# A change to a kernel

A Trainium2 kernel in raw Bass. Each change is traced through the code before it is run; then its result is given, and at the end why.

## The inputs

From the reference program:

~~~python
D_MODEL = 1024
BATCH = 1
SEQ = 256
DEPTH = 2
N_MIXERS = 2
N_SELF_HEADS = 12
N_MEM_HEADS = 4
HEAD_DIM = 64
SELF_WIDTH = N_SELF_HEADS * HEAD_DIM
MEM_WIDTH = N_MEM_HEADS * HEAD_DIM
MIX_WIDTH = SELF_WIDTH + MEM_WIDTH
N_MEM = 256
D_FF = -(-8 * D_MODEL // (3 * 256)) * 256
FOX_Q_BLOCK = 128
MOBA_BLOCK = 256
MOBA_TOPK = 3
MOBA_Q_CHUNK = 32
N_FOX_LAYERS = (DEPTH + 1) // 2
N_MOBA_LAYERS = DEPTH // 2
FOX_PROJ = 3 * SELF_WIDTH + N_SELF_HEADS + MEM_WIDTH
MOBA_PROJ = 3 * SELF_WIDTH + MEM_WIDTH
NEG = -1e30
RMS_EPS = 1e-6
DEPTH_2 = 1
CHUNK = 64
Q_BLOCK = 128
EPS = 1e-6
MLA_HEADS = 8
QK_NOPE = 64
QK_ROPE = 32
QK_HEAD = QK_NOPE + QK_ROPE
V_HEAD = 64
Q_LORA = 256
KV_LORA = 128
ROPE_THETA = 10000.0
LRU_WIDTH = 1024
LRU_BLOCKS = 8
LRU_BW = LRU_WIDTH // LRU_BLOCKS
CONV_WIDTH = 4
LRU_C = 8.0
PEER_HEADS = 8
N_KEYS = 128
N_EXPERTS = N_KEYS * N_KEYS
PEER_DKEY = 256
PEER_HALF = PEER_DKEY // 2
PEER_TOPK = 16
TOKEN_BLOCK = 128
_drawn_inputs = setup_inputs
def setup_inputs(seed=0):
    out = dict(first_inputs(seed))
    for name, value in second_inputs(seed + 1).items():
        if name != "x":
            out[name + "_2"] = value
    return out
def setup_inputs(seed=0):
    import zlib
    import numpy as np
    out = dict(_drawn_inputs(seed))
    spreads = {}
    factors = {'norm_mix': 3.374,
     'norm_mem': 8.0,
     'b_ada_2': 2.693,
     'norm1_g_2': 8.0,
     'q_a_norm_g_2': 8.0,
     'kv_a_norm_g_2': 8.0,
     'q_norm_g_2': 8.0,
     'k_norm_g_2': 8.0,
     'conv_b_2': 5.206,
     'b_rg_2': 30.474,
     'b_ig_2': 21.498,
     'norm2_g_2': 44.634}
    for name, (base, spread) in spreads.items():
        noise = np.random.default_rng([zlib.crc32(name.encode()), seed]).standard_normal(out[name].shape)
        drawn = base * np.exp(spread * noise) if base else spread * noise
        out[name] = __import__('jax').numpy.asarray(drawn.astype(out[name].dtype))
    for name, factor in factors.items():
        out[name] = (out[name] * factor).astype(out[name].dtype)
    return out
~~~

## The kernel

This version passes the check below. Parts that the changes do not touch are left out, as marked.

~~~python
from contextlib import ExitStack
import numpy as np
import concourse.bass as bass
from concourse import mybir
P = 128
T = 256
NB = T // P
D = 1024
KC = D // P
FF = 2816
NF = FF // P
HEADS = 12
ITEMS = 32
DH = 64
QKH = 96
NOPE, ROPE = 64, 32
MH = 8
# ... lines 18 to 23 left out
EXPK = 16
# ... lines 25 to 29 left out
SLOTS = 8
# ... lines 31 to 33 left out
V_LAG = 6
NO_ROW = float(1 << 20)
NKEYS = 128
# ... lines 37 to 43 left out
ALU = mybir.AluOpType
# ... lines 45 to 51 stand in the diff
         ("q", 3, 1), ("k", 3, 1), ("q", 4, 1), ("k", 4, 1), ("v", 4, 0), ("v", 5, 0),
         ("q", 5, 1), ("k", 5, 1), ("wo", 0, 1), ("wo", 1, 1)) + tuple(("wo", c, 0) for c in range(2, KC))
FREE_STEPS = (5, 10, 11, 17)
# ... lines 55 to 61 stand in the diff
STARTING = 13
PROJ_UNITS = [33, 32]
LAYER_AT = [0, PROJ_UNITS[0] + 3 * NF]
FUSED_AT = [LAYER_AT[0] + 5, LAYER_AT[1] + 4]
def stream_order():
    order = []
    for layer in range(2):
        at, gate = LAYER_AT[layer], 1 - layer
# ... lines 70 to 92 left out
def group_steps():
    steps, at = [], 0
    for _, _, k in FUSED:
# ... lines 96 to 104 stand in the diff
LX_AT = LAT_AT + 3
# ... lines 106 to 116 left out
LX_TAKEN = sum(ACT_TILES) + 3
LATENT_TAKEN = LX_TAKEN + KC + 1 + 8
# ... lines 119 to 125 stand in the diff
                  ("norm_ffn1", 8), ("norm_final", 8), ("norm1", 8), ("norm2", 8), ("q_a", 2), ("kv_a", 1),
                  ("conv_w", 32), ("conv_b", 8), ("b_rg", 8), ("b_ig", 8), ("lam", 8), ("b_ada", 48),
                  ("b_f", 1)):
    COLS[_name] = _at
    _at += _n
N_COLS = _at
# ... lines 132 to 138 left out
def two_blocks(nc, wstream, x_t, mem_t, cols, const, head_gains, c_rows, positions, w_krope, w_uq, w_ukv,
               w_rg, w_ig, sub_keys, w_ada, expert_u, expert_v, out):
    with ExitStack() as ctx:
        def sb(name, shape, dt=F32):
            return ctx.enter_context(nc.sbuf_tensor(name, shape, dt))
# ... lines 144 to 149 left out
        X = sb("X", [P, KC, T])
        X2L, = beneath("x2_lo", [P, 1, KC, T])
        XN = sb("XN", [P, KC, T])
# ... lines 153 to 157 left out
        SQ = sb("SQ", [P, KC, T])
# ... lines 159 to 166 left out
        QT = attn[:, 0:2048].rearrange("p (c t) -> p c t", c=KC)
        KT = attn[:, 4096:6144].rearrange("p (c t) -> p c t", c=KC)
        V = attn[:, 6144:8192].rearrange("p (b e) -> p b e", b=NB)
# ... lines 170 to 178 left out
        XH, XL = beneath("x_split", [P, 2, KC, T])
# ... lines 180 to 198 left out
        latw = sb("latw", [P, 2 * MH * QKH + MH * 128])
        splits = early_splits
        con = sb("con", [P, N_CONST])
        col = sb("col", [P, N_COLS])
# ... lines 203 to 213 left out
        RS = sb("RS", [P, T])
# ... lines 215 to 223 stand in the diff
        nmax = sb("nmax", [P, 8])
        ssum = sb("ssum", [P, 8])
        rsum = sb("rsum", [P, 8])
        FY, FG, FT, FQ = (mid[:, a * T:(a + 1) * T] for a in range(16, 20))
# ... lines 228 to 240 left out
        QQ = [(ada if j < 8 else latw)[:, (j % 8) * T:(j % 8 + 1) * T] for j in range(16)]
        S = mid[:, 0:4096]
# ... lines 243 to 251 left out
        expert_uv = nc.dram_tensor("expert_uv", (NKEYS * NKEYS, 2 * D), F32).ap()
        UV = [t[:, 2 * D * s:2 * D * (s + 1)]
              for t, s in ((attn, 0), (attn, 2), (attn, 3), (late, 0), (late, 1), (attn, 1), (late, 2), (late, 3))]
# ... lines 255 to 260 stand in the diff
        small = tk[:, 1024:1536]
# ... lines 262 to 280 left out
        def colv(name, c=0):
            return col[:, COLS[name] + c:COLS[name] + c + 1]
        PS = ctx.enter_context(nc.psum_tensor("PS", [P, 8, 512], F32))
# ... lines 284 to 288 left out
        mh_ready, ml_ready = sem("mh_ready"), sem("ml_ready")
        xh_ready, xl_ready = sem("xh_ready"), sem("xl_ready")
# ... lines 291 to 293 left out
        row_set, scale_ready, fgate_ready = sem("row_set"), sem("scale_ready"), sem("fgate_ready")
        mem_landed = sem("mem_landed")
        cols_loaded, x_loaded, setup_loaded = sem("cols_loaded"), sem("x_loaded"), sem("setup_loaded")
        const_loaded = sem("const_loaded")
# ... lines 298 to 300 left out
        tile_for = {"act": sem("tile_for_act"), "vec": sem("tile_for_vec"), "res": sem("tile_for_residual"),
                    "std": sem("sum_for_std")}
        took = {"act": sem("act_took"), "vec": sem("vec_took"), "res": x_updated, "std": sem("std_ready")}
        residual_squared, summed = sem("residual_squared"), sem("summed")
        squared, normed, mem_normed = sem("squared"), sem("normed"), sem("mem_normed")
# ... lines 306 to 315 left out
        keys_loaded, scaled = sem("keys_loaded"), sem("scaled")
# ... lines 317 to 338 left out
        row_landed = [sem(f"row_landed{k}") for k in range(SLOTS)]
# ... lines 340 to 347 left out
            def due(s, k=1):
                awaited[s.name] = awaited.get(s.name, 0) + k
                return awaited[s.name]
            def one(s, k=1):
                made[s.name] = made.get(s.name, 0) + k
                return 1
            def own(s):
                return made[s.name]
# ... lines 356 to 375 left out
        group_at = group_steps()
# ... lines 377 to 393 left out
        def separate(rows):
            return rows // SLOTS * (SLOTS - len(JOINT)) + sum(k not in JOINT for k in range(rows % SLOTS))
# ... lines 396 to 401 stand in the diff
        def weighed_at(i):
            return [r for r in (i - SLOTS, i) if r >= 0 and joint(r) == (r == i)]
        def spread_at(i):
            return [r for r in (i, i + 1 - SLOTS) if r >= 0 and joint(r) == (r == i)]
# ... lines 406 to 418 left out
        def _(sp):
# ... lines 420 to 468 left out
        def _(gp):
# ... lines 470 to 504 left out
            gp.wait_ge(down_done, 2 * NF)
            for dst, src in ((wuq, w_uq), (wukv, w_ukv), (wrg[:], w_rg), (wig[:], w_ig)):
                gp.dma_start(dst, src).then_inc(latent_loaded, 16)
            join_rows(30)
# ... lines 509 to 515 stand in the diff
                    gp.wait_ge(joined_beside, 16 * (JOINS - paced[0]))
                    for j in range(UNDER_WAY):
                        gp.wait_ge(rows_joined[j], 16 * (paced[0] // UNDER_WAY + (j < paced[0] % UNDER_WAY)))
                    gp.wait_ge(idx_ready, 1)
                elif i == EXPK // 2 or k == 0:
                    gp.wait_ge(idx_ready, n + 2)
                if i in freed_by_query:
                    gp.wait_ge(query_made, freed_by_query[i])
                s = i % SLOTS
                at = bass.IndirectOffsetOnAxis(ap=idx[:, n % 3, k:k + 1], axis=0)
# ... lines 526 to 532 stand in the diff
                else:
                    if i >= SLOTS:
                        gp.wait_ge(dot_ready, i - SLOTS + 1)
                    gp.indirect_dma_start(UV[s][:, 0:D], None, expert_u, at).then_inc(row_landed[s], 16)
            def row_v(i):
                s = i % SLOTS
                if joint(i):
                    return
                gp.wait_ge(rows_picked, separate(i + 1))
                if i >= SLOTS:
                    gp.wait_ge(row_used, weighed_by[i - SLOTS])
                gp.indirect_dma_start(UV[s][:, D:2 * D], None, expert_v,
                                      bass.IndirectOffsetOnAxis(ap=idx_v[:, s:s + 1], axis=0),
# ... lines 546 to 552 stand in the diff
            due, one, own = counts()
            free = {}
            made = {"act": 0, "vec": 0, "res": 0, "std": 0}
            unit = [0]
            def begin(bank):
                if bank in free:
                    pe.wait_ge(*free[bank])
            def handed(bank, by):
                made[by] += 1
                free[bank] = (took[by], made[by])
                return 1
# ... lines 564 to 569 left out
            def tile_T(bank, by, src, waits=None):
                begin(bank)
                w = next_unit()
                for k in range(KC):
                    if waits is not None:
                        pe.wait_ge(waits, due(waits))
                    mm = pe.matmul(PS[:, bank, 0:T], w(k), src[:, k, :], start=(k == 0), stop=(k == KC - 1))
# ... lines 577 to 583 stand in the diff
                            pe.wait_ge(lo_waits, due(lo_waits))
                        mm = pe.matmul(out, hi_of(u)[:, k * P:(k + 1) * P], xl[:, k, :], start=False,
                                       stop=last and k == KC - 1)
                    return mm
                pe.wait_ge(hi_ready, u + 1 if i is None else i * RING + (u + 1))
                for k in range(KC):
                    if hi_waits is not None:
                        pe.wait_ge(hi_waits, due(hi_waits))
                    mm = pe.matmul(out, hi_of(u)[:, k * P:(k + 1) * P], xh[:, k, :], start=(k == 0), stop=False)
                    if k == 0:
# ... lines 594 to 607 stand in the diff
                begin(6)
                for b in range(NB):
                    mm = pe.matmul(PS[:, 6, 2 * b:2 * b + 2], rs[:, b * P:(b + 1) * P], first_row[:], start=True, stop=True)
                mm.then_inc(tile_for["act"], handed(6, "act"))
            def pair_half(bank, u, half, x):
                if half == 0:
                    begin(bank)
                xh, xl = x
# ... lines 616 to 635 left out
                mm.then_inc(tile_for["std"], handed(bank, "std"))
            def chunk_sum(bank, src=SQ, units=ones[:, 0:P], steps=KC - 1):
                pe.wait_ge(summed, due(summed, steps))
                begin(bank)
                pe.matmul(PS[:, bank, 0:T], units, src[:, 0, :], start=True, stop=True).then_inc(
                    tile_for["std"], handed(bank, "std"))
# ... lines 642 to 699 left out
            def attend(layer, now, before, earlier):
                if now is not None:
                    group_scores(layer, now)
                if earlier is not None:
                    group_values(layer, earlier)
                if before is not None:
                    group_turn(layer, before)
# ... lines 707 to 718 left out
            pair_taken = {}
            def first_block(layer):
                at, base = LAYER_AT[layer], group_base[layer]
# ... lines 722 to 732 stand in the diff
                pair_half(bank["vm", 1], at + 3, 1, mem)
# ... lines 734 to 768 stand in the diff
                    u, s = out_at + c, len(FUSED) - KC + c
                    begin(bank["wo", c])
# ... lines 771 to 774 left out
                    before, earlier = group_at[s], before
# ... lines 776 to 955 left out
            before, earlier = None, None
            for c in range(16):
# ... lines 958 to 968 left out
                before, earlier = now, before
# ... lines 970 to 984 left out
                    mm.then_inc(tile_for["vec"], handed(at, "vec"))
            for c in range(KC):
# ... lines 987 to 989 left out
                mm.then_inc(tile_for["vec"], handed(at, "vec"))
            for c in range(KC):
                at, u = bank["wo", c], WO2_AT + c
                begin(at)
# ... lines 994 to 1000 stand in the diff
                    for q in range(2):
                        j = 2 * h + q
# ... lines 1003 to 1011 stand in the diff
                else:
                    u = SPLIT_UNITS + j - SIDE
# ... lines 1014 to 1021 stand in the diff
                pe.wait_ge(query_landed[j // 2], 16 * 2)
                pe.wait_ge(shift_set, 1)
                for k in range(KC):
                    if j == 0 and b == 0:
                        pe.wait_ge(gained, due(gained))
                    x = (XU[:, k, 0, :], XU[:, k, 1, 0:P])[b] if j < 2 else XU[:, k, :, :]
                    n = (P + 1, P)[b] if j < 2 else 2 * P + 2
# ... lines 1029 to 1037 stand in the diff
                    for c in range(4):
                        mm = pe.transpose(PS[:, 4 + 2 * b + g, c * P:(c + 1) * P],
                                          XN[:, 4 * g + c, b * P:(b + 1) * P], ident)
                    mm.then_inc(h2_ready, 1)
            def weigh(i):
                for r in weighed_at(i):
                    weigh_row(r)
# ... lines 1045 to 1058 left out
            taken = early_query(1, 0)
# ... lines 1060 to 1063 left out
            taken = early_query(1, 1)
# ... lines 1065 to 1074 left out
            taken = early_query(5, 0)
# ... lines 1076 to 1079 left out
            def weigh_rows(first, last):
                with pe.Fori(0, (last - first) // SLOTS) as turn:
                    for m in range(SLOTS):
                        r = first + m if joint(m) else first + m - SLOTS
                        pe.wait_ge(v_landed[m], turn * 16 + 16 * (r // SLOTS + 1))
                        pe.wait_ge(diag_ready, turn * SLOTS + spread_by[r])
                        for g in range(2):
# ... lines 1087 to 1105 stand in the diff
                    q = NATURAL_AT.index(k)
# ... lines 1107 to 1120 left out
        def _(act):
            due, one, own = counts()
            act.dma_start(MEM[:], mem_t).then_inc(mem_landed, 16)
            act.dma_start(col[:], cols).then_inc(cols_loaded, 16)
            act.dma_start(ring[:, 0:D], wstream[0][:, 0:D]).then_inc(unit_landed[0], 16)
            act.dma_start(X[:], x_t).then_inc(x_loaded, 16)
            act.wait_ge(blank_set, 1)
            def squares(src, chunks=KC, updated=None, dst=SQ):
                for c in range(chunks):
# ... lines 1130 to 1137 stand in the diff
            def split_hi(u, i=None):
                if u >= SPLIT_UNITS:
                    return
                v = 16 * (u // RING + 1)
                act.wait_ge(unit_landed[u % RING], v if i is None else i * 16 + v)
                if u >= SPLITS and not fills_wait(u):
                    act.wait_ge(split_begun, u - 1 if i is None else i * RING + (u - 1))
                act.activation(hi_of(u), raw(u), ACT.Copy).then_inc(hi_ready, 1)
            def chunks_hi(dst, src, s, done, chunks=range(KC)):
                for c in chunks:
                    act.wait_ge(s, due(s))
                    act.activation(dst[:, c, :], src[:, c, :], ACT.Copy).then_inc(done, 1)
            def take(dst, src, func=ACT.Copy, **kw):
                act.wait_ge(tile_for["act"], due(tile_for["act"]))
                act.activation(dst, src, func, **kw).then_inc(took["act"], one(took["act"]))
# ... lines 1153 to 1175 left out
            def forget_gate():
                act.wait_ge(fgate_ready, 1)
                act.activation(FG[:], FY[:], ACT.Abs).then_inc(act_step, one(act_step))
                act.wait_ge(act_step, own(act_step))
                act.activation(FG[:], FG[:], ACT.Exp, scale=-1.0).then_inc(act_step, one(act_step))
                act.wait_ge(lam_ready, 1)
                act.activation(spl[:, 1, :], spl[:, 0, :], ACT.Exp, scale=-1.0).then_inc(act_step, one(act_step))
# ... lines 1183 to 1188 stand in the diff
                    return PS[:, bank[kind, c], 0:T]
                def value_tile(kind, c):
                    return PS[:, bank[kind, c], :].rearrange("p (b e) -> p b e", b=NB)
                def take_values(cols, src, q):
                    act.wait_ge(tile_for["act"], due(tile_for["act"]))
                    for b in range(NB):
                        ins = act.activation(V[:, b, cols], src[:, b, :], ACT.Copy, scale=token_scale[:, q, b:b + 1])
                    ins.then_inc(took["act"], one(took["act"]))
                def take_scale(q):
                    take(token_scale[:, q, :], PS[:, 6, 0:2 * NB].rearrange("p (b j) -> p b j", b=NB)[:, :, 0])
                    act.wait_ge(took["act"], own(took["act"]))
                if layer == 0:
                    split_hi(at + 5)
                    take_scale(0)
# ... lines 1203 to 1219 stand in the diff
                        group_exps(layer, before)
                    if earlier is not None:
                        group_turned(layer, earlier)
# ... lines 1223 to 1243 stand in the diff
                    if earliest is not None:
                        group_heads(layer, earliest)
                    group_turned(layer, earlier)
# ... lines 1247 to 1250 left out
                    before, earlier, earliest = group_at[len(FUSED) - KC + c], before, earlier
# ... lines 1252 to 1322 left out
            for c in range(KC):
                act.activation(XH[:, c, :], X[:, c, :], ACT.Copy, scale=colv("norm_mix0", c)).then_inc(xh_ready, 1)
            split_hi(4)
            for c in range(KC):
                act.activation(XN[:, c, :], X[:, c, :], ACT.Square).then_inc(residual_squared, 1)
            for layer in range(2):
# ... lines 1329 to 1335 stand in the diff
            act.wait_ge(gsf_set, 1)
            for c in range(KC):
                act.wait_ge(x_updated, due(x_updated))
                act.activation(XGH[:, c, 0:T], X[:, c, :], ACT.Copy, scale=gsf[:, c:c + 1]).then_inc(xh_ready, 1)
                if c % 2 == 0:
                    act.activation(SQ[:, c, :], X[:, c, :], ACT.Square).then_inc(squared, 1)
# ... lines 1342 to 1410 left out
            def decays(chunks):
                for c in chunks:
                    act.activation(TH[:, c, :], SQ[:, c, :], ACT.Tanh, scale=spl[:, 2, c:c + 1])
                    act.activation(SQ[:, c, :], SQ[:, c, :], ACT.Exp,
                                   scale=spl[:, 3, c:c + 1]).then_inc(decay_ready, one(decay_ready))
            before, earlier, earliest = None, None, None
            for c in range(16):
# ... lines 1418 to 1437 left out
                before, earlier, earliest = now, before, earlier
# ... lines 1439 to 1448 left out
            for c in range(KC):
                if c < KC - 1:
                    split_hi(WO2_AT + c + 3)
                act.wait_ge(x_updated, due(x_updated))
                act.activation(SQ[:, c, :], X[:, c, :], ACT.Square).then_inc(residual_squared, 1)
# ... lines 1454 to 1463 stand in the diff
                act.activation(gexp[:, par, 0:EXPK], best2[:, par, :], ACT.Exp, bias=gexp[:, par, 17:18],
                               accum_out=gexp[:, par, 16:17]).then_inc(gexp_ready, 1)
            def spread_weight(i):
                if SLOTS <= i < LAST_FROM:
                    act.wait_ge(row_used, weighed_by[i - SLOTS])
                act.wait_ge(w_ready, i + 1)
                act.activation(diagonal(i), ident, ACT.Copy,
                               scale=wts[:, i % 8:i % 8 + 1]).then_inc(diag_ready, 1)
# ... lines 1472 to 1491 left out
            for c in range(KC):
                act.wait_ge(scaled, c + 1)
                act.activation(XN[:, c, :], XN[:, c, :], ACT.Identity, bias=mod[:, 24 + c:25 + c]).then_inc(normed, 1)
            exp_best(0)
# ... lines 1496 to 1516 stand in the diff
                    if n == 8 and k - 1 in GATE_AT:
                        g = GATE_AT.index(k - 1)
                        take(G2[:, g * 512:(g + 1) * 512], PS[:, 4 + g, :])
# ... lines 1520 to 1524 left out
        def _(ve):
            due, one, own = counts()
            slopes = [2.0 ** (-8.0 * (h + 1) / HEADS) for h in range(HEADS)]
            def invert_rms(dst=RS, done=vec_step):
                ve.wait_ge(took["std"], due(took["std"]))
                ve.reciprocal(dst[:], dst[:]).then_inc(done, one(done))
                ve.wait_ge(done, own(done))
# ... lines 1532 to 1537 left out
            def add_squares(src):
                ve.wait_ge(residual_squared, due(residual_squared, KC))
                for n in (4, 2, 1):
                    ve.tensor_tensor(SQ[:, 0:n, :], src[:, 0:n, :], src[:, n:2 * n, :], ALU.add).then_inc(summed, one(summed))
                    ve.wait_ge(summed, own(summed))
                    src = SQ
            def gained_parts(dst, src, name, hi, ready, done):
                for c in range(KC):
                    ve.wait_ge(ready, due(ready))
                    ve.scalar_tensor_tensor(dst[:, c, :], src[:, c, :], colv(name, c), hi[:, c, :].bitcast(F32),
                                            ALU.mult, ALU.subtract).then_inc(done, one(done))
            def scale_norm(dst, src, gain, rs, done, chunks=range(KC)):
                for c in chunks:
                    ve.scalar_tensor_tensor(dst[:, c, :], src[:, c, :], gain[:, c:c + 1], rs[:],
                                                     ALU.mult, ALU.mult).then_inc(done, one(done))
# ... lines 1553 to 1557 left out
            def chunks_lo(dst, src, hi, ready, done, chunks=range(KC)):
                for c in chunks:
                    ve.wait_ge(ready, due(ready))
                    ve.tensor_tensor(dst[:, c, :], src[:, c, :], hi[:, c, :].bitcast(F32),
                                     ALU.subtract).then_inc(done, one(done))
            def gain(name):
                return col[:, COLS[name]:COLS[name] + 8]
# ... lines 1565 to 1604 left out
            def first_block(layer):
                at, bank = LAYER_AT[layer], banks[layer]
                def take_scaled(dst, tile, rs, scale=None):
                    ve.wait_ge(tile_for["vec"], due(tile_for["vec"]))
                    src = PS[:, bank[tile], 0:T]
                    if scale is None:
                        ins = ve.tensor_tensor(dst, src, rs[:], ALU.mult)
                    else:
                        ins = ve.scalar_tensor_tensor(dst, src, scale, rs[:], ALU.mult, ALU.mult)
# ... lines 1614 to 1651 stand in the diff
                        ve.wait_ge(vec_step, own(vec_step))
                        ve.tensor_tensor_scan(FT[:], ones, FY[:], 0.0, ALU.mult, ALU.add).then_inc(fcum_ready, one(fcum_ready))
                        ve.wait_ge(sp_ln, due(sp_ln))
                        ve.tensor_tensor(spl[:, 1, :], spl[:, 1, :], spl[:, 4, :], ALU.add).then_inc(vec_step, one(vec_step))
                        ve.wait_ge(vec_step, own(vec_step))
                        ve.tensor_scalar(spl[:, 2, :], spl[:, 1, :], LRU_C, None, ALU.mult).then_inc(vec_step, one(vec_step))
# ... lines 1658 to 1664 stand in the diff
                    if before is not None:
                        group_tops(layer, before)
                    if s:
                        split_lo(FUSED_AT[layer] + s + 1)
                    if before is not None:
# ... lines 1670 to 1676 stand in the diff
                        q = FREE_STEPS.index(s)
                        if layer == 0:
                            scale_norm(MN, MEM, gain("norm_mem1"), RM, mem_normed, range(2 * q, 2 * q + 2))
                        else:
                            trig(q // 2, q % 2)
                    before, earlier, earliest = group_at[s], before, earlier
                out_at = FUSED_AT[layer] + len(FUSED) - KC
                for c in range(HELD):
# ... lines 1685 to 1692 left out
                    before, earlier, earliest = group_at[len(FUSED) - KC + c], before, earlier
# ... lines 1694 to 1727 left out
            def feed_forward(layer):
# ... lines 1729 to 1823 left out
                for c in range(KC):
# ... lines 1825 to 1828 left out
                    ve.tensor_tensor(X[:, c, :], X[:, c, :], PS[:, 4 + c // 2, (c % 2) * T:(c % 2 + 1) * T],
                                              ALU.add).then_inc(x_updated, one(x_updated))
                    if layer and c % 2:
                        ve.wait_ge(x_updated, own(x_updated))
# ... lines 1833 to 1840 stand in the diff
                    ve.tensor_copy(hs8[:, 0, 0:NB], pos_i[:, :]).then_inc(vec_step, one(vec_step))
# ... lines 1842 to 1845 left out
                ve.tensor_scalar(ang[:, 6 + b, q * 16:q * 16 + 16], ang[:, b, q * 16:q * 16 + 16],
                                      float(np.float32(1 / (2 * np.pi))), 0.25 * q, ALU.mult, ALU.add).then_inc(vec_step, one(vec_step))
# ... lines 1848 to 2031 left out
                    ve.wait_ge(tile_for["vec"], due(tile_for["vec"]))
# ... lines 2033 to 2076 left out
                    ve.wait_ge(tile_for["vec"], due(tile_for["vec"]))
# ... lines 2078 to 2080 left out
                ve.wait_ge(tile_for["vec"], due(tile_for["vec"]))
# ... lines 2082 to 2322 left out
    for layer in range(2):
# ... lines 2324 to 2334 left out
        gate, up = _tiles(n["w_gate_up"][layer][:, :FF]), _tiles(n["w_gate_up"][layer][:, FF:])
# ... lines 2336 to 2404 left out
~~~

## The check

Each version is built for the chip and then run in the instruction-level simulator with its race detector on. The run must end, and the outputs must be finite and agree with the reference within bounds. A version can fail by a data race, a semaphore race, a deadlock, NaN or inf, wrong values, a read of memory that it has not written, or a refusal by the build. The simulator fills memory that was never written with NaN and refuses most reads of bytes that still belong to an earlier tile.

## Change 1, to the kernel above

~~~diff
--- before.py
+++ after.py
@@ -45,7 +45,7 @@
 ACT = mybir.ActivationFunctionType
 AXX = mybir.AxisListType.X
 LAYER_TILES = [21, 20]
-ACT_TILES = [6, 20]
+ACT_TILES = [6, 7]
 PAIRS = 4
 FUSED = (("qm", 0, 0), ("qm", 1, 1), ("q", 0, 1), ("k", 0, 1), ("v", 0, 1), ("v", 1, 0),
          ("q", 1, 1), ("k", 1, 1), ("q", 2, 1), ("k", 2, 1), ("v", 2, 0), ("v", 3, 0),
@@ -55,7 +55,7 @@
 PAIR_ORDER = (6, 7, 0, 1, 2, 3, 4, 5)
 HELD = 3
 EARLY = 6
-FQ_BANK = 1
+FQ_BANK = 6
 NORM_BANK = 3
 ROPE_BANK = 6
 WARM = 6
@@ -96,9 +96,20 @@
         steps.append(at if k else None)
         at += k
     return steps
-QUERY_AT = (2, 6)
 EARLY_ROWS = 4
-SCORES_AT = 8
+BOTH, FIRST, SECOND = range(0, 2), range(0, 1), range(1, 2)
+QUERIES = {n: ((2 * n + 6, FIRST, 4, 6), (2 * n + 7, FIRST, 8, 10)) for n in range(1, 5)}
+QUERIES[0] = ((6, FIRST, 6, None), (6, SECOND, 8, 10), (7, FIRST, 10, None), (7, SECOND, 12, 14))
+QUERIES[5] = ((8, SECOND, 1, 3), (9, SECOND, 3, 5), (10, SECOND, 8, 10), (11, SECOND, 10, 12))
+QUERIES[6] = ((12, SECOND, 2, 4), (13, SECOND, 5, 7))
+QUERIES[7] = ((14, SECOND, 1, 3), (15, SECOND, 3, 5))
+SCORES = {n: ((n + 3, FIRST, 12, 14),) for n in range(2, 5)}
+SCORES[0] = ()
+SCORES[1] = ((3, BOTH, 1, 3), (4, FIRST, 12, 14))
+SCORES[5] = ((4, SECOND, 6, 8), (5, SECOND, 13, 15))
+SCORES[6] = ((6, SECOND, 8, 10),)
+SCORES[7] = ((7, SECOND, 6, 8),)
+NATURAL_H2_AT = 10
 NATURAL_AT = (2, 4, 6, 8)
 GATE_AT = (10, 12)
 LAT_AT = sum(LAYER_TILES) + 2 * PAIRS + 2 * (KC + 3 * NF)
@@ -119,7 +130,7 @@
 RGIG_TAKEN = LATENT_TAKEN + KC + KC
 QUERIES_FROM = RGIG_TAKEN + 16 + 4
 SCORES_FROM = QUERIES_FROM + 3
-FINAL_TAKEN = SCORES_FROM + 8 * 3 + 4 + 2
+FINAL_TAKEN = SCORES_FROM + 8 * 3 + 4 * 3 + 4 + 2
 COLS = {}
 _at = 0
 for _name, _n in (("norm_mix0", 8), ("norm_mix1", 8), ("norm_mem0", 8), ("norm_mem1", 8), ("norm_ffn0", 8),
@@ -215,9 +226,9 @@
         RM = sb("RM", [P, T])
         mod = sb("mod", [P, 48])
         adat = sb("adat", [P, ADA_SLOTS])
-        spare = sb("spare", [P, 1])
+        spare = sb("spare", [P, 4])
         first_row = sb("first_row", [P, 2])
-        token_scale = sb("token_scale", [P, 2, NB])
+        token_scale = sb("token_scale", [P, 3, NB])
         blank = sb("blank", [P, P])
         gs1 = sb("gs1", [P, 8])
         gs2 = sb("gs2", [P, 8])
@@ -255,6 +266,7 @@
         apart = [k for k in range(SLOTS) if k not in JOINT]
         LAST = dict(zip(apart, [MEM[:, :, :].rearrange("p c t -> p (c t)"), X[:, :, :].rearrange("p c t -> p (c t)"),
                                 XN[:, :, :].rearrange("p c t -> p (c t)"), ada[:, :], latw[:, 0:2 * D]]))
+        FIRST_TURN = {7: latw[:, 0:2 * D]}
         tk = SQ[:, :, :].rearrange("p c t -> p (c t)")
         TK2, CAND, CAND2 = (tk[:, a * T:(a + 1) * T] for a in range(1, 4))
         CAND8 = CAND2[:, 0:64]
@@ -396,6 +408,8 @@
         def joint(i):
             return i % SLOTS in JOINT or i >= LAST_FROM
         def place(i):
+            if i in FIRST_TURN:
+                return FIRST_TURN[i]
             return LAST[i % SLOTS] if i >= LAST_FROM and i % SLOTS not in JOINT else UV[i % SLOTS]
         def diagonal(i):
             return (LAST_DIAG if i >= LAST_FROM else DIAG)[:, i % SLOTS, :]
@@ -509,7 +523,7 @@
             assert joined[0] == JOINS
             gp.wait_ge(split_begun, WA_AT)
             gp.dma_start(subk[:], sub_keys).then_inc(keys_loaded, 16)
-            freed_by_query = {5: 4, 6: 6, 7: 8}
+            freed_by_query = {5: 4, 6: 6, SLOTS + 7: 8}
             def row(i):
                 n, k = i // EXPK, i % EXPK
                 if i == 0:
@@ -526,7 +540,7 @@
                 if s in JOINT:
                     if i >= SLOTS:
                         gp.wait_ge(row_used, weighed_by[i - SLOTS])
-                    gp.indirect_dma_start(UV[s], None, expert_uv, at).then_inc(row_landed[s], 16)
+                    gp.indirect_dma_start(place(i), None, expert_uv, at).then_inc(row_landed[s], 16)
                 elif i >= LAST_FROM:
                     gp.wait_ge(dot_ready, i - SLOTS + 1)
                     gp.indirect_dma_start(LAST[s], None, expert_uv, at).then_inc(row_landed[s], 16)
@@ -546,7 +560,10 @@
                                       bounds_check=NKEYS * NKEYS - 1, oob_is_err=False).then_inc(v_landed[s], 16)
             for i in range(ROWS):
                 row(i)
-                if i >= V_LAG:
+                if i == SLOTS:
+                    for r in range(SLOTS + 1 - V_LAG):
+                        row_v(r)
+                elif i > SLOTS:
                     row_v(i - V_LAG)
         @block.tensor
         def _(pe):
@@ -577,7 +594,7 @@
                     if k == 0:
                         mm.then_inc(units_begun, 1)
                 mm.then_inc(tile_for[by], handed(bank, by))
-            def split_T(out, u, i, xh, xl, hi_waits=None, lo_waits=None, fine_first=False):
+            def split_T(out, u, i, xh, xl, hi_waits=None, lo_waits=None, fine_first=False, between=None):
                 def fine_activations(last):
                     for k in range(KC):
                         if lo_waits is not None:
@@ -594,14 +611,16 @@
                         mm.then_inc(split_begun, 1)
                 if fine_first:
                     fine_activations(False)
+                if between is not None:
+                    between()
                 pe.wait_ge(units_begun, u + 1 if i is None else i * RING + (u + 1))
                 for k in range(KC):
                     mm = pe.matmul(out, lo_of(u)[:, k * P:(k + 1) * P], xh[:, k, :], start=False,
                                    stop=fine_first and k == KC - 1)
                 return mm if fine_first else fine_activations(True)
-            def proj(bank, u, x, waits=(None, None), by="act", fine_first=False):
+            def proj(bank, u, x, waits=(None, None), by="act", fine_first=False, between=None):
                 begin(bank)
-                mm = split_T(PS[:, bank, 0:T], u, None, x[0], x[1], *waits, fine_first=fine_first)
+                mm = split_T(PS[:, bank, 0:T], u, None, x[0], x[1], *waits, fine_first=fine_first, between=between)
                 mm.then_inc(tile_for[by], handed(bank, by))
             def scale_by_token(q, rs):
                 pe.wait_ge(scale_ready, q + 1)
@@ -722,11 +741,9 @@
                 bank = banks[layer]
                 mem, x = (MEMH, MEML), (XH, XL)
                 taken = {}
-                scaled_by = "act" if layer else "vec"
-                proj(bank["km", 0], at, mem, (mh_ready, ml_ready), by=scaled_by, fine_first=layer == 0)
-                if layer:
-                    chunk_sum(NORM_BANK, steps=3)
-                proj(bank["km", 1], at + 1, mem, by=scaled_by)
+                memory_by = "act" if layer else "vec"
+                proj(bank["km", 0], at, mem, (mh_ready, ml_ready), by=memory_by, fine_first=layer == 0)
+                proj(bank["km", 1], at + 1, mem, by=memory_by)
                 pair_half(bank["vm", 1], at + 2, 0, mem)
                 if layer == 0:
                     scale_by_token(0, RM)
@@ -734,35 +751,34 @@
                 taken["vm", 1] = made["act"]
                 fresh = (xh_ready, xl_ready)
                 if layer == 0:
-                    proj(bank["gate", 0], at + 4, x, fresh, by=scaled_by, fine_first=True)
+                    proj(bank["gate", 0], at + 4, x, fresh, by="vec", fine_first=True)
                     fresh = (None, None)
                 before, earlier = None, None
-                if layer == 0:
-                    pe.wait_ge(const_loaded, 16)
                 for s, (kind, c, _) in enumerate(FUSED[:-KC]):
                     u = FUSED_AT[layer] + s
                     if kind == "v":
                         pair_half(bank["v", c | 1], u, c % 2, x)
                     else:
-                        proj(bank[kind, c], u, x, fresh, by=scaled_by, fine_first=layer == 0 and kind == "qm")
+                        product = (lambda: chunk_sum(7, SQ, start_units, 3)) if (layer, s) == (0, 0) else None
+                        proj(bank[kind, c], u, x, fresh, by="vec", fine_first=kind == "qm", between=product)
                         fresh = (None, None)
-                        if layer == 0 and s == 0:
-                            chunk_sum(7, SQ, start_units, 3)
-                    taken[kind, c] = made["act" if kind == "v" else scaled_by]
+                        if layer and s == 0:
+                            chunk_sum(7, steps=3)
+                    taken[kind, c] = made["act" if kind == "v" else "vec"]
                     if kind == "qm":
-                        pair_taken[layer, 6 + c] = ((scaled_by, taken[kind, c]), ("act", taken["vm", 1]))
+                        pair_taken[layer, 6 + c] = (("vec", taken[kind, c]), ("act", taken["vm", 1]))
                     for p in range(6):
                         if (kind, c) == (("v", p + 1) if p % 2 == 0 else ("k", p)):
-                            pair_taken[layer, p] = ((scaled_by, taken["k", p]), ("act", taken["v", p | 1]))
-                    if layer == 0 and (kind, c) == ("qm", 1):
-                        scale_by_token(1, RS)
-                    if layer == 0 and (kind, c) == ("v", 0):
+                            pair_taken[layer, p] = (("vec", taken["k", p]), ("act", taken["v", p | 1]))
+                    if (kind, c) == ("qm", 1):
+                        scale_by_token(layer + 1, RS)
+                    if layer == 0 and (kind, c) == ("q", 1):
                         pe.wait_ge(fcum_ready, due(fcum_ready))
-                        begin(FQ_BANK)
+                    attend(layer, group_at[s], before, earlier)
+                    if layer == 0 and (kind, c) == ("q", 1):
                         for b in range(NB):
                             mm = pe.transpose(PS[:, FQ_BANK, b * P:(b + 1) * P], FT[:, b * P:(b + 1) * P], ident)
                         mm.then_inc(tile_for["vec"], handed(FQ_BANK, "vec"))
-                    attend(layer, group_at[s], before, earlier)
                     before, earlier = group_at[s], before
                 out_at = FUSED_AT[layer] + len(FUSED) - KC
                 for c in range(HELD):
@@ -994,7 +1010,6 @@
                 mm = split_T(PS[:, at, 0:T], u, None, YH, YL, *((yh_ready, yl_ready) if c == 0 else (None, None)))
                 mm.then_inc(tile_for["res"], handed(at, "res"))
             unit[0] = SPLIT_UNITS
-            due(normed, 2 * KC)
             def key_scores(h, bank, blocks=range(NB)):
                 begin(bank)
                 for b in blocks:
@@ -1003,9 +1018,10 @@
                         mm = pe.matmul(PS[:, bank, b * T + q * NKEYS:b * T + (q + 1) * NKEYS],
                                        QQ[j][:, b * P:(b + 1) * P], subk[:, j, :], start=True, stop=True)
                 mm.then_inc(tile_for["act"], handed(bank, "act"))
-            def query(j):
+            def query(j, b, taken):
                 at = 2 + j % 2
-                begin(at)
+                if b == 0 or j >= 8:
+                    begin(at)
                 if j < SIDE:
                     pe.wait_ge(query_landed[j // 2], 16 * 2)
                     w = side[j]
@@ -1014,8 +1030,10 @@
                     pe.wait_ge(unit_landed[u % RING], 16 * (u // RING + 1))
                     w = raw(u)
                 for k in range(KC):
-                    mm = pe.matmul(PS[:, at, 0:T], w[:, k * P:(k + 1) * P], XN[:, k, :], start=(k == 0), stop=(k == KC - 1))
-                mm.then_inc(tile_for["act"], handed(at, "act"))
+                    mm = pe.matmul(PS[:, at, b * P:(b + 1) * P], w[:, k * P:(k + 1) * P], XN[:, k, b * P:(b + 1) * P],
+                                   start=(k == 0), stop=(k == KC - 1))
+                if taken:
+                    mm.then_inc(tile_for["act"], handed(at, "act"))
             def early_query(j, b):
                 at = early_bank(j, b)
                 begin(at)
@@ -1029,9 +1047,9 @@
                     mm = pe.matmul(PS[:, at, 0:n], side[j][:, k * P:(k + 1) * P], x, start=(k == 0), stop=(k == KC - 1))
                 mm.then_inc(query_made, handed(at, "act"))
                 return made["act"]
-            def scores_of(h):
+            def scores_of(h, blocks):
                 pe.wait_ge(took["act"], made["act"])
-                key_scores(h, 6 + h % 2)
+                key_scores(h, 6 + h % 2, blocks)
             def natural_h2(b):
                 for g in range(2):
                     begin(4 + 2 * b + g)
@@ -1087,19 +1105,18 @@
                             mm = pe.matmul(PS[:, 2 * (first // (8 * EXPK)) + g, :], DIAG[:, m, :],
                                            UV[m][:, D + g * 512:D + (g + 1) * 512], start=False, stop=False, skip_group_check=True)
                         mm.then_inc(row_used, 1)
-            for n in range(5):
+            for n in range(8):
                 for k in range(EXPK):
                     if n or k >= EARLY_ROWS:
                         weigh(n * EXPK + k)
-                    if k in QUERY_AT:
-                        query(2 * (n + 3) + QUERY_AT.index(k))
-                    if k == SCORES_AT:
-                        scores_of(n + 3)
-            weigh_rows(5 * EXPK, 6 * EXPK)
-            natural_h2(1)
-            weigh_rows(6 * EXPK, 8 * EXPK - SLOTS)
-            for i in range(8 * EXPK - SLOTS, 8 * EXPK):
-                weigh(i)
+                    for h, blocks, at, _ in SCORES[n]:
+                        if k == at:
+                            scores_of(h, blocks)
+                    for j, blocks, at, taken_at in QUERIES[n]:
+                        if k == at:
+                            query(j, blocks[0], taken_at is not None)
+                    if n == 7 and k == NATURAL_H2_AT:
+                        natural_h2(1)
             for k in range(EXPK):
                 weigh(8 * EXPK + k)
                 if k in NATURAL_AT:
@@ -1130,8 +1147,8 @@
                     if updated is not None:
                         act.wait_ge(updated, due(updated))
                     act.activation(dst[:, c, :], src[:, c, :], ACT.Square).then_inc(squared, 1)
-            def early_table(func):
-                act.activation(spare[:, 0:1], col[:, 0:1], func)
+            def early_table(func, place=0):
+                act.activation(spare[:, place:place + 1], col[:, 0:1], func)
             def std(bank, width, dst=RS):
                 act.wait_ge(tile_for["std"], due(tile_for["std"]))
                 act.activation(dst[:], PS[:, bank, 0:T], ACT.Sqrt, bias=EPS, scale=1.0 / width).then_inc(took["std"], 1)
@@ -1183,6 +1200,7 @@
                 act.wait_ge(act_step, own(act_step))
                 act.activation(FG[:], FG[:], ACT.Ln, bias=1.0).then_inc(fgate_logs, 1)
                 act.activation(spl[:, 1, :], spl[:, 1, :], ACT.Ln, bias=1.0).then_inc(sp_ln, 1)
+                early_table(ACT.Exp, 1)
             def first_block(layer):
                 at, bank = LAYER_AT[layer], banks[layer]
                 def tile(kind, c):
@@ -1203,17 +1221,20 @@
                     take_values(slice(768, D), value_tile("vm", 1), 0)
                     split_hi(at + 6)
                     std(7, D)
+                    early_table(ACT.Exp, 2)
                 else:
                     split_hi(at + 2)
                     take(KT[:, 6, :], tile("km", 0))
                     split_hi(at + 3)
-                    early_table(ACT.Sqrt)
-                    std(3, D)
+                    for c in range(KC):
+                        act.activation(SQ[:, c, :], X[:, c, :], ACT.Square).then_inc(residual_squared, 1)
                     take(KT[:, 7, :], tile("km", 1))
                     split_hi(at + 4)
-                    chunks_hi(XH, XN, normed, xh_ready)
+                    early_table(ACT.Sqrt)
+                    split_hi(at + 5)
                     take(V[:, :, 768:D], value_tile("vm", 1))
-                    split_hi(at + 5)
+                    std(7, D)
+                    early_table(ACT.Exp, 3)
                 before, earlier, earliest = None, None, None
                 for s, (kind, c, _) in enumerate(FUSED[:-KC]):
                     if before is not None:
@@ -1223,21 +1244,12 @@
                     if earliest is not None:
                         group_heads(layer, earliest)
                     split_hi(FUSED_AT[layer] + s + 2)
-                    if layer == 0 and s == 0:
+                    if layer == 0 and s == 5:
                         forget_gate()
-                    if layer == 0:
-                        if (kind, c) == ("qm", 1):
-                            take_scale(1)
-                        elif kind == "v" and c % 2:
-                            take_values(slice((c // 2) * T, (c // 2 + 1) * T), value_tile("v", c), 1)
-                    elif kind == "q":
-                        take(QT[:, c, :], tile("q", c), scale=DH ** -0.5)
-                    elif kind == "qm":
-                        take(QT[:, 6 + c, :], tile("qm", c), scale=DH ** -0.5)
-                    elif kind == "k":
-                        take(KT[:, c, :], tile("k", c))
-                    elif c % 2:
-                        take(V[:, :, (c // 2) * T:(c // 2 + 1) * T], value_tile("v", c))
+                    if (kind, c) == ("qm", 1):
+                        take_scale(layer + 1)
+                    elif kind == "v" and c % 2:
+                        take_values(slice((c // 2) * T, (c // 2 + 1) * T), value_tile("v", c), layer + 1)
                     before, earlier, earliest = group_at[s], before, earlier
                 out_at = FUSED_AT[layer] + len(FUSED) - KC
                 for c in range(HELD):
@@ -1329,7 +1341,7 @@
                 if layer:
                     for c in range(KC):
                         act.wait_ge(x_updated, due(x_updated))
-                        act.activation(SQ[:, c, :], X[:, c, :], ACT.Square).then_inc(residual_squared, 1)
+                        act.activation(XH[:, c, :], X[:, c, :], ACT.Copy, scale=colv("norm_mix1", c)).then_inc(xh_ready, 1)
                 first_block(layer)
                 feed_forward(layer)
             bank = banks[2]
@@ -1454,10 +1466,12 @@
                 act.activation(XU[:, c, :, 0:P], X[:, c, :].rearrange("p (b t) -> p b t", b=NB), ACT.Copy,
                                scale=gs2[:, c:c + 1]).then_inc(gained, 1)
             std(7, D)
-            def take_query(j):
-                take(QQ[j], PS[:, 2 + j % 2, 0:T])
-            def take_scores(h):
-                take(S[:, h * 512:(h + 1) * 512], PS[:, 6 + h % 2, :])
+            def take_query(j, blocks):
+                cols = slice(blocks[0] * P, (blocks[-1] + 1) * P)
+                take(QQ[j][:, cols], PS[:, 2 + j % 2, cols])
+            def take_scores(h, blocks):
+                cols = slice(blocks[0] * T, (blocks[-1] + 1) * T)
+                take(S[:, h * 512:(h + 1) * 512][:, cols], PS[:, 6 + h % 2, cols])
             def exp_best(n):
                 par = n % 2
                 act.wait_ge(best_ready, n + 1)
@@ -1496,21 +1510,23 @@
             for j in range(2, 4):
                 shift_query(j, slice(0, T), j + 3)
             take(S[:, T:2 * T], PS[:, 6, T:2 * T])
-            take_scores(1)
+            take_scores(1, BOTH)
             weight(0)
             shift_query(4, slice(0, T), 7)
             for i in range(1, EARLY_ROWS):
                 weight(i)
             shift_query(5, slice(0, T), 8)
-            take_scores(2)
+            take_scores(2, BOTH)
             for n in range(GROUPS):
                 for k in range(EXPK):
                     if n or k >= EARLY_ROWS:
                         weight(n * EXPK + k)
-                    if n < 5 and k - 1 in QUERY_AT:
-                        take_query(2 * (n + 3) + QUERY_AT.index(k - 1))
-                    if n < 5 and k - 1 == SCORES_AT:
-                        take_scores(n + 3)
+                    for j, blocks, _, at in QUERIES.get(n, ()):
+                        if k == at:
+                            take_query(j, BOTH if j < 8 else blocks)
+                    for h, blocks, _, at in SCORES.get(n, ()):
+                        if k == at:
+                            take_scores(h, blocks)
                     if n == 8 and k - 1 in NATURAL_AT:
                         q = NATURAL_AT.index(k - 1)
                         take(XNAT[:, q // 2, (q % 2) * 512:(q % 2 + 1) * 512], PS[:, 4 + q % 2, :])
@@ -1614,38 +1630,37 @@
                     ins.then_inc(took["vec"], one(took["vec"]))
                 if layer:
                     split_lo(at + 2)
-                    invert_rms()
-                    scale_norm(XN, X, gain("norm_mix1"), RS, normed, range(0, 4))
                     split_lo(at + 3)
-                    scale_norm(XN, X, gain("norm_mix1"), RS, normed, range(4, KC))
-                    chunks_lo(XL, XN, XH, xh_ready, xl_ready)
+                    gained_parts(XL, X, "norm_mix1", XH, xh_ready, xl_ready)
                     split_lo(at + 4)
+                    add_squares(SQ)
                     split_lo(at + 5)
+                    invert_rms(RS, scale_ready)
                 else:
                     split_lo(at + 2)
                     invert_rms(RM, scale_ready)
                     split_lo(at + 3)
                     gained_parts(XL, X, "norm_mix0", XH, xh_ready, xl_ready)
                     split_lo(at + 4)
-                    for c in range(2):
-                        take_scaled(KT[:, 6 + c, :], ("km", c), RM)
+                    take_scaled(KT[:, 6, :], ("km", 0), RM)
                     add_squares(XN)
+                    take_scaled(KT[:, 7, :], ("km", 1), RM)
                     split_lo(at + 5)
                     split_lo(at + 6)
                     invert_rms(RS, scale_ready)
                     take_scaled(FY[:], ("gate", 0), RS)
-                    ve.wait_ge(took["vec"], own(took["vec"]))
-                    ve.tensor_scalar(FY[:], FY[:], colv("b_f"), None, ALU.add).then_inc(fgate_ready, one(fgate_ready))
                 before, earlier, earliest = None, None, None
                 for s, (kind, c, _) in enumerate(FUSED[:-KC]):
-                    if layer == 0 and s == 0:
+                    if layer == 0 and s == 3:
+                        ve.wait_ge(took["vec"], own(took["vec"]))
+                        ve.tensor_scalar(FY[:], FY[:], colv("b_f"), None, ALU.add).then_inc(fgate_ready, one(fgate_ready))
                         lam = col[:, COLS["lam"]:COLS["lam"] + 8]
                         ve.tensor_scalar(spl[:, 4, :], lam, -1.0, 0.0, ALU.mult, ALU.max).then_inc(vec_step, one(vec_step))
                         ve.wait_ge(vec_step, own(vec_step))
                         ve.scalar_tensor_tensor(spl[:, 0, :], spl[:, 4, :], 2.0, lam, ALU.mult, ALU.add).then_inc(vec_step, one(vec_step))
                         ve.wait_ge(vec_step, own(vec_step))
                         ve.tensor_scalar(spl[:, 0, :], spl[:, 0, :], 0.0, None, ALU.max).then_inc(lam_ready, one(lam_ready))
-                    if layer == 0 and s == 2:
+                    if layer == 0 and s == 6:
                         ve.wait_ge(const_loaded, 16)
                         ve.wait_ge(fgate_logs, due(fgate_logs))
                         ve.scalar_tensor_tensor(FY[:], FY[:], 0.0, FG[:], ALU.min, ALU.subtract).then_inc(vec_step, one(vec_step))
@@ -1658,7 +1673,7 @@
                         ve.wait_ge(setup_loaded, 16 * 4)
                         ve.tensor_tensor(gains[:, 1, 0:NOPE], gains[:, 1, 0:NOPE], gains[:, 0, 0:NOPE], ALU.mult).then_inc(vec_step, one(vec_step))
                         ve.tensor_scalar(spl[:, 3, :], spl[:, 1, :], -LRU_C, None, ALU.mult).then_inc(sp_ready, one(sp_ready))
-                    if layer == 0 and (kind, c) == ("v", 1):
+                    if layer == 0 and (kind, c) == ("k", 1):
                         ve.wait_ge(tile_for["vec"], due(tile_for["vec"]))
                         ve.tensor_copy(FQ[:], PS[:, FQ_BANK, 0:T]).then_inc(took["vec"], one(took["vec"]))
                         ve.wait_ge(took["vec"], own(took["vec"]))
@@ -1670,7 +1685,7 @@
                         group_normalise(layer, before)
                     if earliest is not None:
                         group_low(layer, earliest)
-                    if layer == 0 and kind != "v":
+                    if kind != "v":
                         heads = KT[:, c, :] if kind == "k" else QT[:, c + (6 if kind == "qm" else 0), :]
                         take_scaled(heads, (kind, c), RS, None if kind == "k" else DH ** -0.5)
                     if s in FREE_STEPS:
@@ -1833,8 +1848,6 @@
                         ve.tensor_tensor(SQ[:, c, :], X[:, c, :], X[:, c, :], ALU.mult).then_inc(odd_squared, 1)
                 if layer:
                     split_lo(u - 1)
-                else:
-                    add_squares(SQ)
                 ve.wait_ge(x_updated, own(x_updated))
             def trig(b, q):
                 if b == 0 and q == 0:
~~~

### Trace

1. Hunks in order.
- `ACT_TILES` [6, 20] becomes [6, 7], and `FQ_BANK` 1 becomes 6.
- `QUERIES` and `SCORES` tables replace `QUERY_AT` and `SCORES_AT`; `FINAL_TAKEN` gains 12.
- `spare` and `token_scale` grow by a few columns.
- `FIRST_TURN` puts row 7 in `latw`; `freed_by_query` key 7 becomes 15; `row_v` starts at i = 8.
- `split_T` gains `between`.
- In PE `first_block`, layer 1 moves to scaling after projection, the `const_loaded` wait goes, and the FQ transpose moves to ("q", 1) without `begin`.
- `due(normed, 2 * KC)` goes; queries and scores are split by block; the `weigh_rows` calls for groups 5 to 7 are unrolled.
- ACT and VectorE follow suit; `forget_gate` moves to s = 5, the log-gate work to s = 6 and the FQ copy to ("k", 1); `add_squares(SQ)` leaves `feed_forward`.

2. Does `ACT_TILES` match? Layer 0 takes scale 0, vm, scale 1 and three v pairs, which is 6. Layer 1 takes km0, km1, vm, scale 2 and three v pairs, which is 7. `sum(ACT_TILES) + 3` agrees.

3. Does `FINAL_TAKEN` match? Old loop takes: 10 queries and 5 scores. New query takes: n=0 gives 2, n=1..4 give 8, n=5 gives 4, n=6 and n=7 give 2 each, so 18. Scores: 2+1+1+1+2+1+1 = 9. The growth is 8+4 = 12, the added `4 * 3`.

4. Could a waiter counting in threes from `SCORES_FROM` see a wrong head? With nine takes before the loop, q6 and q7 are 10 and 11, head 3 is 12, q8 and q9 are 13 and 14, and head 4 FIRST is 15. Heads 5, 6 and 7 FIRST are 18, 21 and 24. The old spacing is kept for the first block. SECOND scores of heads 4..7 are 27, 30, 33 and 36. The VectorE lines that wait for scores are left out, so neither their thresholds nor the group at which they start head 3 can be settled.

5. Split queries: `query(6, 0, False)` at k=6 begins bank 2 and writes columns 0:128. `query(6, 1, True)` at k=8 writes 128:256 and hands the bank over; ACT takes BOTH at k=10. The second `start=True` clears written-bits of the bank, but the first half accumulates no more. The Trainium skill's PSUM page says that only bits are cleared, so the data stands. For j ≥ 8 both halves call `begin`, as `if b == 0 or j >= 8` shows.

6. Row 7 in `latw`: QQ[8..15] cover `latw[:, 0:2048]`, exactly `FIRST_TURN[7]`. ACT first writes QQ[8] in group 1 at k=6, after query 8's tile, which PE issues at n=1, k=4. If slot 7 is in `JOINT`, `weighed_at(7)` weighs row 7 at i=7, ahead on the in-order PE. The five entries of `LAST` allow that reading, although `JOINT` itself is left out. Row 15 then waits `query_made` ≥ 8 and `row_used`.

7. `row_v`: at i=8, `range(8 + 1 - 6)` gives rows 0, 1, 2, and i=9 gives row 3. The last trip, i=255, gives 249, which is past `LAST_FROM` if that is 248. An apart row 0 is weighed at `weigh(8)`, so the later start leaves its consumer behind it.

8. FQ without `begin(6)`: what was last in bank 6? `scale_by_token(1, RS)` at s=1 is read by `take_scale(1)` in ACT at s=1. ACT runs `forget_gate` at s=5, and its `fgate_logs` feeds VectorE at s=6, then `fcum_ready`, then PE. That reader is therefore ordered. Whether `attend` uses bank 6 is left out. The count order is q1, FQ, k1 on PE; VectorE takes q1 at s=6, then FQ and k1 at s=7. They agree.

9. Gate chain for deadlock: VectorE s=3 sets `fgate_ready` and `lam_ready`; ACT s=5 makes the logs; VectorE s=6 makes FT; PE waits for it at s=6. Each printed source precedes its wait.

10. Layer 1: ACT copies XH and squares X into SQ; `add_squares(SQ)` gives three `summed`, and `chunk_sum(7, steps=3)` waits three. `invert_rms(RS, scale_ready)` is the third increment, and `scale_by_token(2, RS)` waits 3. `token_scale` has three columns. XH is now written at each `x_updated` of the feed-forward; what lies beneath it is left out.

11. Which waits went with `pe.wait_ge(const_loaded, 16)`? It stood before the loop over `FUSED` and covered every constant that PE reads in the loop. The diff adds no PE wait in its place. The only printed wait that remains is VectorE's, moved from s == 2 to s == 6.

12. What does PE read before that point? FQ itself is safe: VectorE waits for the constants, makes FT, and PE waits `fcum_ready`. The attention groups start earlier, however. ("qm", 1, 1) at s=1 gives group 0, and `attend` at s=2 runs `group_turn(layer, before)` for it. Groups 0 to 3 follow at s = 1..4, and with `before` they are turned at s = 2..5. By its name and by the `group_turned` that ACT runs after it, that is a PE transpose, and a transpose reads an identity, as the FQ line's `ident` does.

13. Is another order available? At s=2 PE can depend on VectorE's `group_normalise(0)`. Before the change VectorE had waited `const_loaded` at s=2, ahead of that work. Now that happens at s=6, after group 3's normalisation at s=5. ACT's `forget_gate` shows no such wait either. The DMA page makes the completion semaphore the order a reader has, so neither queue position alone nor elapsed time replaces it. `con` is written by that DMA, and the definitions of `ident` and the body of `group_turn` are left out. That `ident` lies in `con` is the likely reading, since PE's wait stood directly before the groups.

14. `due(normed, 2 * KC)` had skipped 16 counts on PE, while the printed removal deletes only 8 increments (`scale_norm(XN, X, ... normed)` in layer 1). If PE later waits through `due(normed)` for h2, it could now be met by 8 older increments. No such wait is printed, so this stays open.

15. Weighing: counts, banks and the gate chain hold. The exposed place is PE's transposes of groups 0 to 3, which lost the wait on the constant DMA and have no printed substitute before s=6. The most probable first failure is an unordered DMA write and PE read of the constant tile. The `normed` skip and bank 6 rank behind it. The forecast is a data race, with a real chance that an unseen line covers it.

Verdict before the run: it fails with a data race (chance of passing: 42 in 100).

### Result

The version failed with a data race.

~~~text
RaceCondition: Single-core race (core 0)
READ(XN) without proper synchronization with prior op WRITE(XN) which is Activation instruction #798, but this READ is only synchronized with Activation instructions through #794.
Prior Instruction I-10435 : ACT Activation wait:S[scaled]>=1 out=[dt.float32@XN_set:[[2048, 128], [1, 256]]] in=[dt.float32@XN_set:[[2048, 128], [1, 256]], dt.float32@mod_set+24:[[48, 128], [1, 1]], 1, 0] func=ActivationFunctionType.Identity  update:S[normed]++1
Current Instruction I-8008 :  PE Matmult wait:S[std_ready]>=6 out=[dt.float32@PS_set+2048:[[4096, 128], [1, 128]]] in=[dt.float32@con_set:[[2720, 128], [1, 128]], dt.float32@XN_set:[[2048, 128], [1, 128]]] start_tensor_calc=True stop_tensor_calc=True is_transpose=True tile_size=(128, 128) tile_position=(0, 0) 
~~~

## Trying a fix

Step 14: ACT #798 writes `XN` chunk 0 and raises `normed`; PE I-8008, the transpose into bank 4 in `natural_h2`, is ordered only through #794. Removing 8 of 16 older counts warranted `due(normed, KC)`, not deletion; PE's `normed` wait is likely in a left-out line.

~~~diff
--- before.py
+++ after.py
@@ -1011,4 +1011,5 @@
                 mm.then_inc(tile_for["res"], handed(at, "res"))
             unit[0] = SPLIT_UNITS
+            due(normed, KC)
             def key_scores(h, bank, blocks=range(NB)):
                 begin(bank)
~~~

Skipping 8 counts lets PE's next `normed` wait name a value from 9 to 16, which only ACT's eight writes of `XN` can reach. If the left-out code made a different number of older increments, the wait would be met early or hang; the old 16 less the 8 deleted supports 8. No instruction is added. The first fault may still hide one in row 7, split scores or the constants wait, so some doubt remains. Chance of passing: 85 in 100.

The patched version passed the check.

The run confirms `due(normed, KC)`: the race is gone and the check ends clean, though the patched version was not run on a chip. It cures the fault and gives up nothing of the change: the call only moves PE's count, adding no wait. It can act only through a later `due(normed)` on PE; none is printed, so the run shows that such a wait stands in left-out lines. The eight older increments are not printed either; their number is read from the old 16 less the 8 deleted. The dropped `const_loaded` wait drew no report but was not tested alone. No other printed place shows the same slip.

## Why change 1 failed

Rule, from the code: a wait meant for new increments of a cumulative semaphore must name the number of earlier increments still made plus the new ones it stands for. Before the change the skip of 16 protected PE's reads. Values 1 to 8 were already reached; 9 to 16 need ACT's eight writes of `XN` that add `mod`. A chip could give wrong values too: the Trainium skill's architecture page has engines synchronise only through semaphores. PE could transpose values before their bias (not run).

The trace in hindsight. The class was right but the main cause wrong: steps 11 to 13 led to the constant DMA. Step 14 decided it, recounting correctly 16 skipped against 8 deleted, yet left it open.

Step 15 is false in "The exposed place is PE's transposes of groups 0 to 3" (the reported read is the transpose in `natural_h2`), in "an unordered DMA write and PE read of the constant tile" (true pair: ACT's write and PE's read of XN) and in "The `normed` skip and bank 6 rank behind it"; the skip was the reported fault. Its "counts, banks and the gate chain hold" is false as to counts: PE's `normed` count does not hold.

The message bears out step 13's reading that `ident` lies in `con`. The patched version also lacks PE's `const_loaded` wait and uses bank 6 as the failing one does, and the check reports neither; what orders the early groups is left out. Steps 4, 6, 7, 8 and 10 also leaned on left-out lines.

To carry over. When a change deletes increments of a semaphore whose waits are counted cumulatively, lower each later skip that counted them, such as `due(normed, 2 * KC)`, by the number deleted; dropping the whole skip while older increments remain lets those meet the wait.
